# A change to a kernel

A Trainium2 kernel in raw Bass. Each change is traced through the code before it is run; then its result is given, and at the end why.

## The inputs

From the reference program:

~~~python
D_MODEL = 2048
BATCH = 1
SEQ = 256
DEPTH = 1
A_HEADS = 16
A_KV_HEADS = 4
A_HEAD_DIM = 64
A_GROUP = A_HEADS // A_KV_HEADS
WINDOW = 128
A_BLOCK = 128
A_Q_WIDTH = A_HEADS * A_HEAD_DIM
A_KV_WIDTH = A_KV_HEADS * A_HEAD_DIM
N_BUCKETS = 32
MAX_DISTANCE = 128
B_HEADS = 4
B_KEY_DIM = 128
B_VAL_DIM = 256
B_QK_WIDTH = B_HEADS * B_KEY_DIM
B_V_WIDTH = B_HEADS * B_VAL_DIM
B_GATE_RANK = 16
B_GATE_TAU = 16.0
B_CHUNK = 64
D_FF = -(-(8 * D_MODEL) // (3 * 256)) * 256
EPS = 1e-6
NEG_INF = -1e30
IN_SPLITS = (A_Q_WIDTH, A_KV_WIDTH, A_KV_WIDTH,
             B_QK_WIDTH, B_QK_WIDTH, B_V_WIDTH, B_GATE_RANK, B_V_WIDTH,
             D_MODEL, D_MODEL)
IN_WIDTH = sum(IN_SPLITS)
CHUNK = 64
Q_BLOCK = 128
ROPE_THETA = 500000.0
N_MEM = 256
MLA_HEADS = 8
MLA_NOPE = 128
MLA_ROPE = 64
MLA_V = 128
MLA_Q_LORA = 512
MLA_KV_LORA = 256
DSA_HEADS = 8
DSA_HEAD_DIM = 128
DSA_ROT = DSA_HEAD_DIM // 4
IDX_HEADS = 16
IDX_DIM = 64
IDX_ROT = IDX_DIM // 4
TOPK_MAX = 256
X_HEADS = 4
def setup_inputs(seed=0):
    out = dict(first_inputs(seed))
    for name, value in second_inputs(seed + 1).items():
        if name != "x":
            out[name + "_2"] = value
    return out
def setup_inputs(seed=0):
    import zlib
    import numpy as np
    out = dict(_drawn_inputs(seed))
    spreads = {}
    factors = {'sinks': 4.952,
     'gla_norm_g': 3.458,
     'g_cq_2': 8.0,
     'g_ckv_2': 8.0,
     'g_cross_2': 8.0,
     'g_mem_2': 8.0,
     'g_mlp_2': 9.563,
     'g_final_2': 7.934}
    for name, (base, spread) in spreads.items():
        noise = np.random.default_rng([zlib.crc32(name.encode()), seed]).standard_normal(out[name].shape)
        drawn = base * np.exp(spread * noise) if base else spread * noise
        out[name] = __import__('jax').numpy.asarray(drawn.astype(out[name].dtype))
    for name, factor in factors.items():
        out[name] = (out[name] * factor).astype(out[name].dtype)
    return out
~~~

## The kernel

This version passes the check below. Parts that the changes do not touch are left out, as marked.

~~~python
from contextlib import ExitStack
import numpy as np
import concourse.bass as bass
from concourse import mybir
F32 = mybir.dt.float32
F32R = mybir.dt.float32r
I32 = mybir.dt.int32
ALU = mybir.AluOpType
ACT = mybir.ActivationFunctionType
X = mybir.AxisListType.X
P = 128
SEQ, D = 256, 2048
NT = SEQ // P
DC = D // P
# ... lines 15 to 22 left out
G_HEADS, G_KEY, G_VAL, G_RANK, CHUNK = 4, 128, 256, 16, 64
MID = P // 2
M_HEADS, M_NOPE, M_ROPE, M_VAL = 8, 128, 64, 128
S_HEADS, S_DIM, S_ROT = 8, 128, 32
# ... lines 27 to 32 left out
C_HEADS, C_DIM = 4, 128
# ... lines 34 to 37 left out
NEAR, FAR, START, EARLY = "near", "far", "start", "early"
def sevens(n, plans, home=NEAR, ring=((), ()), sums="pool", lhs="hT", by="pool"):
    return dict(n=n, plans=plans, home=home, ring=ring, sums=sums, lhs=lhs, by=by)
# ... lines 41 to 44 left out
SIG_B = sevens((3,), ("0011S01S01S01",), home=EARLY, ring=((0, 1, 2),), sums="dve", lhs="xT", by="dve")
# ... lines 46 to 65 left out
IN1_OBG = IN1_GLOW + G_RANK
IN1_GA = IN1_OBG + G_HEADS * G_VAL
IN1_GB = IN1_GA + D
# ... lines 69 to 76 left out
def constants():
# ... lines 78 to 86 left out
    half = M_ROPE // 2
# ... lines 88 to 99 left out
TRANSPOSES = {
# ... lines 101 to 149 left out
def attention_slots(kind):
    a, n = GROUP0[kind], NGROUPS[kind]
    slots = []
# ... lines 153 to 162 left out
def make_block(w, k0, kc, c0, n, lhs, l0, evac, arg=0, needs=(), turn=0):
    return dict(w=w, k0=k0, kc=kc, c0=c0, n=n, lhs=lhs, l0=l0, evac=evac, arg=arg, needs=needs, norm=NORM_OF.get(w), ahead=0, turn=turn,
                own=False)
# ... lines 166 to 170 left out
def block_pair(w, k0, kc, c0, needs, turn, plan, group, between={}, to=None):
    what, arg = to or ("add", c0)
    b = [make_block(w, k0, kc, c0 + 512 * j, 512, group["lhs"], 0, what, arg + 512 * j, needs, turn) for j in range(2)]
    if to:
        for x in b:
            x["own"] = True
    plain = [k for k in range(kc // CK) if not 1 <= k <= group["n"]]
    k, q, out, part, tiles = [0, 0], 0, [], 0, 0
    for x in plan:
        if x == "S":
            assert min(k) >= 1 and max(k) < len(plain)
            at = [n for n, y in enumerate(out) if y[0] in ("tile", "seven")]
            out[at[-1]:at[-1]] = [("half", h, q, group) for h in range(2)]
            i = at[-2] + (out[at[-2]][0] == "seven")
            out[i:i] = [("summed", sum(y[0] == "tile" for y in out[i:]), q, group)]
            out.append(("seven", b[0], b[1], q, group))
            q += 1
            continue
        j = int(x)
        out.append(("tile", dict(b[1], ahead=1) if j and k[0] < len(plain) else b[j], plain[k[j]]))
        k[j] += 1
        out += between.get(tiles, ())
        tiles += 1
        if q == group["n"] and part < 4:
            out.append(("shared_to", b[0], b[1], group) if to else ("shared", c0, part, group))
            part += 4 if to else 1
        if k[j] == len(plain):
            out.append(("evac", b[j], (0, 1)))
    assert k == [len(plain)] * 2 and q == group["n"], (plan, k, q)
    return out, [("shared", c0, p, group) for p in range(part, 4)]
def both(name):
    return [("T", name, t) for t in range(NT)]
def weave(dense, slots, every):
    out, slots, n, given = [], list(slots), 0, 0
    for s in dense:
        out.append(s)
        if s[0] == "tile":
            n += 1
            if n >= every * (given + 1) and slots:
                out += slots.pop(0)
                given += 1
    for s in slots:
        out += s
    return out
def tile_apart(s):
    return [("part", s[1], s[2], t) for t in range(NT)]
def weave_before_lower(dense, slots):
    out, slots = [], list(slots)
# ... lines 219 to 246 left out
    return dict(n=plan["n"][half], summed=max(plan["n"]), l0=first, home=plan["home"], ring=plan["ring"][half], sums=plan["sums"],
                lhs=plan["lhs"], by=plan["by"], clear=None)
# ... lines 249 to 252 left out
def schedule():
    S = []
    w = lambda c0, n, evac, arg=0, needs=(): block_steps("w_in", 0, DC, c0, n, "xT", 0, evac, arg, needs)
    T = lambda j, t: ("T", f"x{j}", t)
    ssq = lambda n, j: [("ssq", n, j, t) for t in range(NT)]
    roots = lambda n: [("rstd", n, t) for t in range(NT)]
    first = w(0, 512, "qkva", 0, {0: "x0a", 1: "x0b", 2: "x1", 4: "x2", 6: "x3"})
    part = lambda k, t: ("part", first[0][1], k, t)
    S += [("warm", 0), ("gain_T",), T("0a", 0), ("lead",), ("warm", 1), T("0a", 1), ("lead",), part(0, 0), part(0, 1)]
    S += [T("0b", 0), T("0b", 1), ("lead",), part(1, 0), T(1, 0), part(1, 1), T(1, 1), ("lead",)]
    S += [part(2, 0), T(2, 0), part(2, 1), T(2, 1), ("lead",), ("lead",)]
    g = group_of(QKV, 0, 0, DC)
    S += weave(first[3:], [[T(3, 0)] + ssq(1, 0), [T(3, 1)] + ssq(1, 1), ssq(1, 2), ssq(1, 3) + roots(1), [("h_sums", g, 0)]], 1)
# ... lines 266 to 276 stand in the diff
              [("gate_decay",)], both("gq"), [("gate_keys",)], both("gk")]
    slots += [[("state", h)] for h in (0, 2)]
    slots += [[("gla_att", t), ("gla_gain", t)] for t in range(NT)]
    slots += [[("gla_out", 0, 0)], [("gla_out", 0, 2)], [("gla_squares", 0), ("gla_out", 1, 0)], [("gla_root", 0), ("gla_out", 1, 2)]]
# ... lines 281 to 292 stand in the diff
        S += weave(block_steps("w_proj_b", 0, 8, 512 * j, 512, "yT", 8, "merge", 512 * j, ("yb0", "yb1") if not j else ()),
                   [[("h_sums", g[0], 0)] if j == 3 else [], both(f"merged{j - 1}")] if j else [], 1)
    S += [("load_x",), ("gain", 2)]
    merged = tuple(f"merged{j}" for j in range(4))
    one, rest = block_pair("w_out", 0, DC, 0, merged, 0, OUT["plans"][0], g[0], {0: [("h_split", g[0])], 3: both("merged3")})
    two, more = block_pair("w_out", 0, DC, 1024, (), 0, OUT["plans"][1], g[1],
                           {0: rest[:1], 1: rest[1:], 6: pieces_of_norm(2, 0), 8: pieces_of_norm(2, 1), 9: both("u0"), 11: both("u1")})
    assert not more
    S += one + two + pieces_of_norm(2, 2) + pieces_of_norm(2, 3)
    def down(w, k0, turn, units, more, *last):
        needs = (None,) * (6 - len(last)) + last
        g = [group_of(DOWN, half, turn, 24) for half in range(2)]
        one, rest = block_pair(w, k0, 24, 0, needs, turn, DOWN["plans"][0], g[0], {4 - i: both(x) for i, x in enumerate(last[::-1])})
# ... lines 306 to 324 left out
    dense = []
# ... lines 326 to 329 left out
    dense = []
# ... lines 331 to 338 left out
    slots = [[], [], []] + [both(f"iq{j}") for j in range(2)] + [both("ik")]
# ... lines 340 to 345 left out
    dense = []
    for j in range(4):
        dense += block_steps("w_out_2", 0, 8, 512 * j, 512, "xT", 0, "add", 512 * j, () if j else ("a0", "a1"))
    slots = [both("sq0") + both("sk0")] + [both("sq1") + both("sk1")] + attention_slots("S") + [both("s0"), both("s1")]
# ... lines 350 to 362 left out
    values = values[:-2] + tile_apart(values[-2]) + values[-1:] + [("lead",)]
# ... lines 364 to 388 left out
    for t in range(NT):
        S += [("part", last, k, t) for k in range(8 - LEAD, 8)]
        S += [("evac", last, (t,)), ("ssq", 7, 3, t), ("rstd", 7, t)]
        S += [s for j in (0, 2, 1, 3) for s in (("scaled", 7, j, t), ("store", 7, j, t))]
    return number(S)
def hidden_needs(name, n):
    return (None,) * (n - 1) + (name,)
UNIT_STEPS = ("T", "probs_T", "bias_row", "gate_z", "gate_sum", "gate_decay", "state", "gla_att",
# ... lines 397 to 403 stand in the diff
        at = dict(c, nth=seen.get(kind, 0))
        seen[kind] = at["nth"] + 1
        if kind in ("tile", "part"):
            b, k = s[1], s[2]
            if isinstance(b["needs"], dict):
                name = b["needs"].get(k)
# ... lines 410 to 414 left out
            c["lead"] += kind == "tile"
# ... lines 416 to 428 left out
        elif kind == "seven":
            q, group = s[3], s[4]
            own = q not in group["ring"]
# ... lines 432 to 451 left out
        elif kind == "shared":
            at["added"] = c["added"]
            c["added"] += s[2] == 3
            if s[2] == 3:
                for j in range(2):
                    wrote["shared", s[1] // 512 + j] = c["added"]
        elif kind == "sums_back":
            c["back"] += 1
        elif kind == "x_sums":
            at["x_split"] = max(wrote[f"u{j}", 1] for j in range(2))
        elif kind == "evac":
# ... lines 463 to 468 stand in the diff
            c["block"] += 1 in s[2]
            c["hidden"] += 2 * (what == "relu2")
        elif kind == "ssq":
            at["added"] = wrote.get(("shared", s[2]))
            at["block"] = wrote.get(("add", 512 * s[2], s[3]))
            c["squares"] += 2 if s[1] == 3 else 1
        elif kind == "gained":
            at["added"] = wrote.get(("shared", s[2]))
            at["block"] = wrote.get(("add", 512 * s[2], s[3]))
            at["u3"] = wrote.get(("u3", 1))
            wrote["norm"] = s[1]
            wrote["gained", s[2], s[3]] = c["gained"]
# ... lines 481 to 512 left out
            assert c["lead"] == c["tile"] + LEAD
# ... lines 514 to 533 left out
def build(nc, t_in, out):
    SCHEDULE, TILES, LAST_UNIT, SHAPES, LANDED, SEVENTHS = schedule()
    ctx = ExitStack()
    with ctx:
        def sem(name):
            return ctx.enter_context(nc.semaphore(name))
# ... lines 540 to 549 left out
        stat = put("stat", [P, 128])
        sums = put("sums", [P, 9, NT, 4])
# ... lines 552 to 563 left out
        def arena(name, shape, at, dt=F32):
            return put(name, shape, dt, at=ARENA + int(at * K))
        unwanted = arena("unwanted", [P, 512], 104.5, mybir.dt.bfloat16)
        sigB = put("sigB", [P, NT, D], at=X0)
        sigA = arena("sigA", [P, NT, D], 0)
        obg = arena("obg", [P, NT, 1024], 16)
        gain_rows = arena("gain_rows", [DC, P], 16)
        gain_T = arena("gain_T", [P, DC], 18)
        qkva = arena("qkva", [P, NT, 1536], 24)
# ... lines 573 to 575 left out
        still = arena("still", [P, COLS], SH, F32R)
# ... lines 577 to 611 left out
        N, M = max(DOWN["n"]), max(REST_GLU["n"] + REST_RELU["n"])
# ... lines 613 to 672 left out
        acc = [[ctx.enter_context(nc.psum_tensor(f"acc{p}{t}", [P, 512], F32)) for t in range(NT)] for p in range(2)]
# ... lines 674 to 684 left out
        acc_free = [[sem(f"acc{p}{t}_free") for t in range(NT)] for p in range(2)]
        unit_done = sem("unit_done")
        unit_hi = sem("unit_hi")
        unit_free = [sem(f"unit{i}_free") for i in range(2)]
# ... lines 689 to 707 left out
        squares = sem("squares")
        gained = sem("gained")
# ... lines 710 to 713 left out
        result_ready = [sem("result01_ready"), sem("result23_ready")]
        z_exp, z_log = sem("z_exp"), sem("z_log")
        la_ready = sem("la_ready")
        decay_exp = sem("decay_exp")
        gq_ready, gk_ready = sem("gq_ready"), sem("gk_ready")
        obg_tanh = sem("obg_tanh")
# ... lines 720 to 726 stand in the diff
        sums_kept, sums_back, shared_added = sem("sums_kept"), sem("sums_back"), sem("shared_added")
        b_summed, b_hi_split = sem("b_summed"), sem("b_hi_split")
        b_lo_split, shared_read, seven_done = sem("b_lo_split"), sem("shared_read"), sem("seven_done")
        angles_ready, trig_ready = sem("angles_ready"), sem("trig_ready")
        roped = {k: sem(f"roped_{k}") for k in ("idx", "kr", "mq", "dsa")}
        c_squares, c_normed = sem("c_squares"), sem("c_normed")
# ... lines 733 to 740 left out
        def block_read(eng, b, t):
            eng.wait_ge(acc_free[b % 2][t], b // 2 + 1)
# ... lines 743 to 757 left out
        def norm_known(eng, norm, root):
            if norm is not None:
                eng.wait_ge(rstd_ready, root + 1)
        BLOCK = {}
        for s, at in SCHEDULE:
# ... lines 763 to 769 left out
        def piece(name, i, t, norm):
            src, col, width, _, _, _, _ = TRANSPOSES[name]
# ... lines 772 to 799 left out
        def attention(kind):
            if kind == "A":
                return s1, p1, pT1, A_DIM ** -0.5, A_DIM
            scale = {"M": (M_NOPE + M_ROPE) ** -0.5, "S": S_DIM ** -0.5, "C": C_DIM ** -0.5}[kind]
# ... lines 804 to 817 left out
        def left(b, nth, t):
            what, arg, n, ac = b["evac"], b["arg"], b["n"], acc[nth % 2][t]
            to = BUF[what][:, t, arg:arg + n]
            if what == "qkva" and arg < A_HEADS * A_DIM:
                return [(to.rearrange("p (r g d) -> p g r d", r=4, g=2), ac[:].rearrange("p (g r d) -> p g r d", r=4, g=2))]
            if what == "mq":
                heads = ac[:, 0:n].rearrange("p (i d) -> p i d", i=2)
                return [(to[:, 0:256].rearrange("p (i d) -> p i d", i=2), heads[:, :, 0:M_NOPE]),
# ... lines 826 to 832 stand in the diff
        def by_heads(v):
            return v.rearrange("p (g r d) -> p g r d", g=2, r=4)
        def like(b, v):
            return by_heads(v) if b["evac"] == "qkva" else v
        def outputs(kind, t, h, dv):
            to = {"A": qkva, "M": mout, "S": dsa, "C": cqo}[kind]
            return to[:, t, 0:NHEADS[kind] * dv].rearrange("p (i v) -> p i v", v=dv)[:, two_heads(kind, h), :]
# ... lines 840 to 863 left out
        def group_landed(eng, s, at):
            i = at["seven_tile"]
            for h in range(2):
                if s[2] in s[3]["ring"]:
                    eng.wait_ge(w_landed[(i + h) % RING], 16 * LANDED[i + h])
                else:
                    eng.wait_ge(s_landed[h], 16 * (at["places"] + 1))
# ... lines 871 to 876 left out
        block = ctx.enter_context(nc.Block())
        @block.sync
        def _(sp):
# ... lines 880 to 887 left out
            for s, at in SCHEDULE:
# ... lines 889 to 905 left out
                elif s[0] == "seven":
                    b, q, group = s[1], s[3], s[4]
                    r = (b["k0"] + (q + 1) * CK) * P
                    own = q not in group["ring"]
                    if own:
                        sp.wait_ge(lo_split, i - RING + 1)
                        sp.wait_ge(b_summed, 2 * at["seven"])
# ... lines 913 to 949 left out
        def _(pool):
# ... lines 951 to 966 left out
            def rstd(c0, n):
# ... lines 968 to 970 left out
                pool.tensor_tensor(v, v, stat[:, 100:100 + n], ALU.pow).then_inc(rstd_ready, 1)
            def rotate(which, t):
                v, half = heads_view(which, t)
# ... lines 974 to 997 left out
            def b_sums(T, m0, p0, q, r):
                k, m = SEVEN_AT[q], 2 * (m0 + q)
                B = seven_weights(q)
# ... lines 1001 to 1004 left out
            for s, at in SCHEDULE:
                if s[0] == "ssq" and s[1:] == (1, 0, 0):
                    pool.wait_ge(tile_done, 3)
                    pool.dma_start(relb[0:32, :], t_in["rel_bias"]).then_inc(small_in, 16)
                    pool.dma_start(gup[0:G_RANK, :], t_in["w_gate_up"]).then_inc(small_in, 16)
                    pool.dma_start(gup[G_RANK:G_RANK + 1, :], t_in["b_gate"]).then_inc(small_in, 16)
# ... lines 1011 to 1014 left out
                elif s[0] == "gain":
# ... lines 1016 to 1018 left out
                    elif n != 4:
                        pool.wait_ge(gained, at["gained"])
# ... lines 1021 to 1028 left out
                elif s[0] == "gained":
# ... lines 1030 to 1035 left out
                    if n == 3:
                        pool.wait_ge(squares, at["squares"])
                    else:
                        block_read(pool, at["block"], t)
                    if at["added"]:
                        pool.wait_ge(shared_added, at["added"])
                    if n == 2 and j < 2:
                        pool.wait_ge(seven_done, at["seven"])
                    g = gain4 if n == 3 else gain
                    src = u if n == 3 else x_sb
                    pool.tensor_tensor(u[:, t, c], src[:, t, c], g[:, c], ALU.mult).then_inc(gained, 1)
# ... lines 1047 to 1071 left out
                    pool.tensor_tensor(gla[:, t, 0:512], gla[:, t, 0:512], eb[:, t, :], ALU.mult).then_inc(gq_ready, 1)
                elif s[0] == "gate_keys":
                    units_read(pool, LAST_UNIT["gate_sum", 1])
                    for t in range(NT):
                        pool.tensor_tensor(gla[:, t, 512:1024], gla[:, t, 512:1024], enb[:, t, :], ALU.mult).then_inc(
                            gk_ready, 1)
                elif s[0] == "evac" and s[1]["evac"] in ("sigA", "sigB"):
# ... lines 1079 to 1085 stand in the diff
                        pool.tensor_scalar(v, v, 0.5, 0.5, ALU.mult, ALU.add).then_inc(sig_ready, 1)
                elif s[0] == "gla_gain":
                    t = s[1]
                    for arg in (0, 384, 704):
                        block_read(pool, BLOCK["obg", arg], t)
                    v = obg[:, t, :].rearrange("p (h v) -> p h v", h=G_HEADS)
                    pool.tensor_tensor(v, v, glag[:].unsqueeze(1).broadcast_to([P, G_HEADS, G_VAL]), ALU.mult).then_inc(obg_gained, 1)
                elif s[0] == "gla_root":
                    rstd(50 + G_HEADS * s[1], G_HEADS)
                elif s[0] == "evac" and s[1]["evac"] == "merge":
                    j = s[1]["arg"] // 512
                    for t in range(NT):
# ... lines 1098 to 1100 left out
                        pool.tensor_tensor(sigA[:, t, c], sigA[:, t, c], sigB[:, t, c], ALU.add).then_inc(
# ... lines 1102 to 1115 left out
                elif s[0] == "x_split":
                    pool.wait_ge(a_lo_split, at["sums"] + 1)
                    for i, v in enumerate((a_sum_hi, a_sum_lo)):
                        pool.dma_start(keep_sums[i], v[:].bitcast(F32).rearrange("p j i q -> p (j i q)")).then_inc(sums_kept, 16)
                elif s[0] == "h_sums" and s[1]["by"] == "pool":
# ... lines 1121 to 1123 left out
                    pool.wait_ge(seven_done, at["seven"] + 1)
                    if at["kept"]:
                        pool.wait_ge(sums_kept, 32 * at["kept"])
                    input_sums(LHS[group["lhs"]], group["l0"], group["summed"], home["whole"], home["sum"])
                elif s[0] == "sums_back":
                    pool.wait_ge(seven_done, at["seven"] + 1)
                    for i, v in enumerate((a_sum_hi, a_sum_lo)):
                        pool.dma_start(v[:].bitcast(F32).rearrange("p j i q -> p (j i q)"), keep_sums[i]).then_inc(sums_back, 16)
                elif s[0] == "summed" and s[3]["sums"] == "pool":
# ... lines 1133 to 1135 left out
                    pool.wait_ge(x_summed, at["sums"])
                    if s[2] == 0 and s[3]["clear"]:
                        pool.wait_ge(tile_done, s[3]["clear"])
                    B = group_weights(s, at)
                    pool.tensor_tensor(home["b_sum"][:, 0:2], B[:, 2:4], B[:, 0:4:2], ALU.subtract).then_inc(b_summed, 1)
                elif s[0] in ("swiglu_up", "relu2_up"):
                    _, n = loop_of(s)
                    pool.wait_ge(unit_done, at["unit"])
# ... lines 1144 to 1168 left out
        def _(act):
# ... lines 1170 to 1177 left out
            def lead(i):
# ... lines 1179 to 1192 left out
            def hidden_hi(c, t, unit):
                act.wait_ge(unit_done, unit)
# ... lines 1195 to 1201 left out
            for s, at in SCHEDULE:
                U, B = at["unit"], at["block"]
                if s[0] == "lead" or s[0] == "tile":
# ... lines 1205 to 1208 left out
                elif s[0] == "half":
                    h, m, home = s[1], at["seven"], HOME[s[3]["home"]]
                    act.wait_ge(b_summed, 2 * m + h + 1)
                    if h == 0:
                        act.wait_ge(seven_done, m + 1)
                        act.wait_ge(a_lo_split, at["sums"])
                    act.activation(home["b_hi"][:, 2 * h:2 * h + 2], home["b_sum"][:, 2 * h:2 * h + 2], ACT.Copy).then_inc(b_hi_split, 1)
                elif s[0] == "shared" and s[2] == 0:
                    to = HOME[s[3]["home"]]["shared"]
                    act.wait_ge(seven_done, at["seven"] + 1)
                    if at["added"]:
                        act.wait_ge(shared_added, at["added"])
                    act.activation(to[:, 0], psS[:].rearrange("p i k -> p (i k)"), ACT.Copy).then_inc(p1_copied, 1)
                elif s[0] == "shared_to":
                    act.wait_ge(seven_done, at["seven"] + 1)
                    act.activation(own_view(s[1], 0), like(s[1], psS[:].rearrange("p i k -> p (i k)")), ACT.Copy).then_inc(p1_copied, 1)
                elif s[0] == "x_split":
                    act.wait_ge(x_summed, at["sums"] + 1)
                    act.activation(a_sum_hi[:], a_sum[:], ACT.Copy).then_inc(a_hi_split, 1)
                elif s[0] == "h_split":
                    home, v = HOME[s[1]["home"]], slice(0, s[1]["summed"])
                    act.wait_ge(x_summed, at["sums"] + 1)
                    act.activation(home["hi"][:, :, v], home["sum"][:, :, v], ACT.Copy).then_inc(a_hi_split, 1)
                elif s[0] == "scaled" and s[2] < 2:
                    _, n, j, t = s
                    c = slice(512 * j, 512 * j + 512)
                    act.wait_ge(rstd_ready, at["root"] + 1)
                    act.wait_ge(gained, at["gained"] + 1)
                    act.activation(u[:, t, c], u[:, t, c], ACT.Copy, scale=stat[:, 4 * n + t:4 * n + t + 1]).then_inc(
                        result_ready[0], 1)
                elif s[0] == "gain_T":
                    act.wait_ge(gain_turned, 1)
                    act.activation(gain_T[:], psO[:, 0, 0:DC], ACT.Copy).then_inc(gain_T_ready, 1)
                elif s[0] == "ssq":
# ... lines 1243 to 1250 left out
                    if at["added"]:
                        act.wait_ge(shared_added, at["added"])
                    src = mem_sb if n == 0 else x_sb
                    if at["squares"]:
                        act.wait_ge(squares, at["squares"])
                    act.activation(unwanted[:], src[:, t, c], ACT.Square, accum_out=sums[:, n, t, j:j + 1]).then_inc(squares, 1)
                    if n == 3:
                        act.wait_ge(x_gained, 2 * j + t + 1)
                        act.wait_ge(squares, at["squares"] + 1)
                        act.activation(unwanted[:], u[:, t, c], ACT.Square, accum_out=sums[:, 8, t, j:j + 1]).then_inc(
                            squares, 1)
                elif s[0] == "T":
# ... lines 1263 to 1272 left out
                    elif mode == "gain":
                        act.wait_ge(gain_T_ready, 1)
                        act.wait_ge(unit_done, U + 1)
                        for c in range(i0, i0 + n):
                            ins = act.activation(LHS[dst][0][:, c, t * P:(t + 1) * P], bank[U % 2][:, (c - i0) * P:(c - i0 + 1) * P],
                                                 ACT.Copy, scale=gain_T[:, c:c + 1])
                        ins.then_inc(unit_hi, 1)
                    elif mode == "act":
                        act.wait_ge(unit_done, U + 1)
                        scale = G_KEY ** -0.5 if name == "gq" else 1.0
                        act.activation(DST[dst][0:w, i0:i0 + n, t * P:(t + 1) * P], turned(name, U % 2, w, n),
                                       ACT.Copy, scale=scale).then_inc(unit_free[U % 2], 1)
                elif s[0] == "evac":
                    b, what, arg, n = B, s[1]["evac"], s[1]["arg"], s[1]["n"]
                    last = at["tile"] - 1
                    ac = acc[b % 2]
# ... lines 1289 to 1297 stand in the diff
                    elif what == "ckv":
                        acc_ready(act, b, 0, last)
                        norm_known(act, 0, at["root"])
                        act.activation(ckv[:, arg // 512, 0, arg % 512:arg % 512 + n], ac[0][:, 0:n], ACT.Copy, scale=over_rms(0, 0)).then_inc(
                            acc_free[b % 2][0], 1)
                    elif what in BUF and 0 in s[2]:
                        acc_ready(act, b, 0, last)
                        norm_known(act, s[1]["norm"], at["root"])
                        for to, src in left(s[1], b, 0):
                            ins = act.activation(to, src, ACT.Copy, scale=over_rms(s[1]["norm"], 0))
                        ins.then_inc(acc_free[b % 2][0], 1)
                    elif what == "obg":
                        skip = G_RANK if arg == 0 else 0
                        for t in range(NT):
# ... lines 1312 to 1315 left out
                            act.activation(obg[:, t, arg:arg + n - skip], ac[t][:, skip:n], ACT.Tanh,
                                           scale=stat[:, 6 + t:7 + t]).then_inc(
                                obg_tanh, 1)
                    elif what in ("silu", "relu2"):
                        for t in range(NT):
                            acc_ready(act, b, t, last)
                            norm_known(act, s[1]["norm"], at["root"])
                            act.activation(sil[:, t, :] if what == "silu" else hb[:, arg, t, :], ac[t][:],
                                           ACT.Silu if what == "silu" else ACT.Relu,
                                           scale=over_rms(s[1]["norm"], t)).then_inc(acc_free[b % 2][t], 1)
                    elif what in ("sigA", "sigB"):
# ... lines 1327 to 1329 left out
                        for t in range(NT):
                            acc_ready(act, b, t, last)
                            act.activation(buf[:, t, arg:arg + 512], ac[t][:], ACT.Tanh, scale=stat[:, 6 + t:7 + t]).then_inc(
# ... lines 1333 to 1361 left out
                elif s[0] == "gate_sum":
# ... lines 1363 to 1365 left out
                    act.activation(enb[:, t, :], bank[U % 2][:], ACT.Exp, scale=-1.0).then_inc(unit_free[U % 2], 1)
# ... lines 1367 to 1372 left out
                elif s[0] == "gla_squares":
                    t = s[1]
                    units_read(act, U - 1)
                    for h in range(G_HEADS):
                        junk = (eb, enb)[t][:, h // 2, 256 * (h % 2):256 * (h % 2) + 256]
                        act.activation(junk, gla[:, t, 256 * h:256 * h + 256], ACT.Square,
                                       accum_out=stat[:, 50 + 4 * t + h:51 + 4 * t + h]).then_inc(head_squares, 1)
# ... lines 1380 to 1383 left out
                elif s[0] == "idx":
# ... lines 1385 to 1389 left out
                    act.activation(rel[:, n % 2, :, 0:nk], bank[U % 2][:].rearrange("p (i k) -> p i k", i=2)[:, :, 0:nk],
                                   ACT.Relu, scale=1.0 / 32).then_inc(unit_free[U % 2], 1)
                elif s[0] == "c_squares":
                    for i, (c0, n) in enumerate(((0, 512), (512, 256))):
                        for t in range(NT):
                            block_read(act, BLOCK["c", 0], t)
                            block_read(act, BLOCK["c", 416], t)
                            act.activation(mkv[:, t, c0:c0 + n], c_sb[:, t, c0:c0 + n], ACT.Square,
                                           accum_out=stat[:, 66 + 2 * i + t:67 + 2 * i + t]).then_inc(c_squares, 1)
                elif s[0] in ("swiglu_up", "relu2_up"):
# ... lines 1400 to 1408 left out
                    def activated(b, r, more=0):
                        for t in range(NT):
                            act.wait_ge(acc_free[(B + b) % 2][t], (B + b) // 2 + 1 + more + r)
                            v = whole(glu, b, t)
                            act.activation(v, v, ACT.Silu if glu else ACT.Relu, scale=over_rms(2 if glu else 6, t)).then_inc(
                                silu_done if glu else relu_done, 1)
                    def squared(b, r, more=0):
                        for t in range(NT):
                            v = hb[:, b, t, :]
                            act.wait_ge(relu_done, at["relus"] + 2 * b + t + 1 + more * 4 + r * 4)
# ... lines 1419 to 1422 left out
                    def body(r, turns, first):
                        for k in range(16):
# ... lines 1425 to 1436 left out
                            if k == SEVEN_AT[-1] + 2:
                                act.wait_ge(seven_done, m0 + SEVENS + 1 + r * SEVENS)
                                if glu:
                                    act.wait_ge(acc_free[(B + 1) % 2][0], (B + 1) // 2 + r)
# ... lines 1441 to 1451 left out
        def _(pe):
# ... lines 1453 to 1459 left out
            def dense_tile(i, p, free, lhs, l0, kc, n, first, last, more=0, ts=(0, 1)):
                pe.wait_ge(lo_split, i + 1 + more)
                for t in ts:
                    if first and free is not None:
                        pe.wait_ge(acc_free[p][t], free)
# ... lines 1465 to 1503 left out
            def source_ready(name, t, at):
                src, col, w, _, _, _, _ = TRANSPOSES[name]
                if src == "mem":
                    pe.wait_ge(mem_gained, 2 * (col // 512) + t + 1)
                elif src == "x":
# ... lines 1509 to 1512 left out
                    else:
                        pe.wait_ge(x_in[col // 512], 16)
                elif src == "u":
                    pe.wait_ge(gained, at["gained"] + 1)
                elif name[:3] == "glu":
                    block_read(pe, at["block"] - 1, t)
                elif name[:4] == "relu":
                    pe.wait_ge(h2_ready, at["hidden"] - (4 if name in ("relu3", "relu5") else 2) + t + 1)
# ... lines 1521 to 1530 left out
                elif src == "merged":
                    pe.wait_ge(merged_ready, 2 * (col // 512) + t + 1)
# ... lines 1533 to 1567 left out
            for s, at in SCHEDULE:
                U, B = at["unit"], at["block"]
# ... lines 1570 to 1730 left out
                elif s[0] in ("swiglu_up", "relu2_up"):
# ... lines 1732 to 1736 left out
                    def hidden(b, t):
                        transpose_pieces(t, [hb[:, b, t, c * P:(c + 1) * P] for c in range(4)])
                    G0 = at["group"]
                    pe.wait_ge(a_lo_split, at["sums"])
                    def body(r, turns, first):
                        for k, (b, pair, seven) in enumerate(PAIRS):
                            p, free = (B + b) % 2, (B + b) // 2 + r
                            if seven == 0:
                                q = SEVEN_AT.index(k)
                                if first and q == 0 and at["back"]:
                                    pe.wait_ge(sums_back, 32 * at["back"])
# ... lines 1748 to 1759 left out
                        if glu and turns:
                            pe.wait_ge(shared_read, G0 + 2 + r)
                            for t in range(NT):
                                pe.wait_ge(acc_free[(B + 1) % 2][t], (B + 1) // 2 + r)
# ... lines 1764 to 1766 left out
        def _(dve):
# ... lines 1768 to 1772 left out
            def lead(i):
# ... lines 1774 to 1798 left out
            for i, s in enumerate((b_lo_split, b_lo_split, shared_read, seven_done)):
                dve.memset(stat[:, 120 + i:121 + i], 1.0).then_inc(s, 1)
# ... lines 1801 to 1810 left out
            for s, at in SCHEDULE:
                U, B = at["unit"], at["block"]
                if s[0] == "lead" or s[0] == "tile" and "lower later" not in s[3:]:
# ... lines 1814 to 1816 left out
                elif s[0] == "ssq":
                    _, n, j, t = s
                    c = slice(512 * j, 512 * j + 512)
                    if n == 3:
# ... lines 1821 to 1823 left out
                        if at["added"]:
                            dve.wait_ge(shared_added, at["added"])
# ... lines 1826 to 1828 left out
                elif s[0] == "rstd":
                    n, t = s[1], s[2]
                    c = 4 * n + t if n != 3 else 12 + 2 * t
                    dve.wait_ge(squares, at["squares"])
# ... lines 1833 to 1840 left out
                elif s[0] == "half_rms":
                    dve.wait_ge(rstd_ready, at["root"])
                    dve.tensor_scalar(stat[:, 6:8], stat[:, 4:6], 0.5, None, ALU.mult).then_inc(half_known, 1)
                elif s[0] == "norm_x":
                    _, j, t = s
                    v = x_sb[:, t, 512 * j:512 * j + 512]
                    dve.wait_ge(squares, at["squares"])
# ... lines 1848 to 1850 left out
                elif s[0] == "scaled":
# ... lines 1852 to 1856 left out
                    dve.wait_ge(rstd_ready, at["root"] + 1)
                    if j == 2:
                        dve.wait_ge(gained, at["gained"] + 1)
# ... lines 1860 to 1865 left out
                elif s[0] == "T":
                    name, t = s[1], s[2]
                    _, _, w, n, dst, i0, mode = TRANSPOSES[name]
                    if mode == "split":
                        dve.wait_ge(unit_hi, at["split"] + 1)
                        lo(name, U % 2, w, n, LHS[dst], i0, t)
                    elif mode == "halves":
                        dve.wait_ge(unit_hi, at["split"] + 1)
# ... lines 1874 to 1878 left out
                    elif mode == "gain":
                        dve.wait_ge(unit_hi, at["split"] + 1)
# ... lines 1881 to 1893 left out
                elif s[0] == "evac":
                    b, what, arg, n = B, s[1]["evac"], s[1]["arg"], s[1]["n"]
                    last = at["tile"] - 1
                    ac = acc[b % 2]
                    if s[1]["own"]:
                        dve.wait_ge(shared_read, at["group"] + 1)
# ... lines 1900 to 1906 stand in the diff
                        dve.tensor_scalar(ckv[:, arg // 512, 1, arg % 512:arg % 512 + n], ac[1][:, 0:n], over_rms(0, 1), None, ALU.mult).then_inc(
                            acc_free[b % 2][1], 1)
                    elif what in BUF and 1 in s[2]:
                        acc_ready(dve, b, 1, last)
                        norm_known(dve, s[1]["norm"], at["root"])
                        for to, src in left(s[1], b, 1):
                            ins = dve.tensor_scalar(to, src, over_rms(s[1]["norm"], 1), None, ALU.mult)
                        ins.then_inc(acc_free[b % 2][1], 1)
# ... lines 1915 to 1921 stand in the diff
                    elif what in ("gate_a", "merge"):
                        c = slice(arg, arg + 512)
                        if arg == 0:
                            dve.wait_ge(sig_ready, 16)
                        for t in range(NT):
                            acc_ready(dve, b, t, last)
                            sig = sigA if what == "gate_a" else sigB
                            dve.tensor_tensor(sig[:, t, c], sig[:, t, c], ac[t][:], ALU.mult).then_inc(acc_free[b % 2][t], 1)
                    elif what == "relu2":
                        for t in range(NT):
                            block_read(dve, b, t)
                            v = hb[:, arg, t, :]
                            dve.tensor_tensor(v, v, v, ALU.mult).then_inc(h2_ready, 1)
                    elif what == "glu":
                        for t in range(NT):
# ... lines 1937 to 1939 left out
                            dve.scalar_tensor_tensor(out=hb[:, 0, t, :], in0=ac[t][:], scalar=over_rms(2, t), in1=sil[:, t, :],
                                                     op0=ALU.mult, op1=ALU.mult).then_inc(acc_free[b % 2][t], 1)
                    elif what == "add":
# ... lines 1943 to 1946 left out
                        for t in s[2]:
                            acc_ready(dve, b, t, last)
                            v = x_sb[:, t, arg:arg + 512]
                            dve.tensor_tensor(v, v, ac[t][:], ALU.add).then_inc(acc_free[b % 2][t], 1)
# ... lines 1951 to 1953 left out
                elif s[0] == "summed":
                    m, sum_ = at["seven"], HOME[s[3]["home"]]["b_sum"]
                    B = group_weights(s, at)
                    if s[3]["sums"] == "dve":
                        group_landed(dve, s, at)
                        dve.wait_ge(x_summed, at["sums"])
# ... lines 1960 to 1971 left out
                elif s[0] == "shared":
                    _, c0, part, group = s
# ... lines 1974 to 1986 left out
                    else:
# ... lines 1988 to 1994 left out
                        else:
                            dve.tensor_tensor(x_(1, 1), x_(1, 1), to[:, 0], ALU.add).then_inc(shared_added, 1)
                            dve.wait_ge(shared_added, at["added"] + 1)
# ... lines 1998 to 2005 left out
                elif s[0] == "x_split":
                    dve.wait_ge(a_hi_split, at["sums"] + 1)
                    dve.tensor_tensor(a_sum_lo[:], a_sum[:], a_sum_hi[:].bitcast(F32), ALU.subtract).then_inc(a_lo_split, 1)
                elif s[0] == "h_sums" and s[1]["by"] == "dve":
# ... lines 2010 to 2012 left out
                    dve.wait_ge(seven_done, at["seven"] + 1)
# ... lines 2014 to 2020 left out
                elif s[0] == "h_split":
                    home, v = HOME[s[1]["home"]], slice(0, s[1]["summed"])
                    dve.wait_ge(a_hi_split, at["sums"] + 1)
                    dve.tensor_tensor(home["lo"][:, :, v], home["sum"][:, :, v], home["hi"][:, :, v].bitcast(F32),
                                      ALU.subtract).then_inc(a_lo_split, 1)
                elif s[0] == "scores":
                    g = s[1]
                    kind, t, h, nk = GROUPS[g]
                    sb_, _, _, scale, _ = attention(kind)
# ... lines 2030 to 2054 left out
                elif s[0] == "output":
# ... lines 2056 to 2063 left out
                    dve.tensor_tensor(outputs(kind, t, h, dv), out_bank(kind, g)[:, :, 0:dv],
                                      stat[:, 118:120].unsqueeze(2).broadcast_to([P, 2, dv]), ALU.mult).then_inc(out_done, 1)
# ... lines 2066 to 2163 left out
                elif s[0] == "c_norm":
                    dve.wait_ge(rstd_ready, at["c_root"] + 1)
                    dve.wait_ge(gcq_in, 32)
                    for i, (c0, n) in enumerate(((0, 512), (512, 256))):
                        for t in range(NT):
                            v = c_sb[:, t, c0:c0 + n]
                            dve.scalar_tensor_tensor(out=v, in0=v, scalar=stat[:, 66 + 2 * i + t:67 + 2 * i + t],
                                                     in1=gcq[:, c0:c0 + n], op0=ALU.mult, op1=ALU.mult).then_inc(c_normed, 1)
                elif s[0] in ("swiglu_up", "relu2_up"):
                    glu, n = loop_of(s)
                    T, m0, S0, own = at["tile"], at["seven"], at["split"], steps[0]
# ... lines 2175 to 2259 left out
~~~

## The check

Each version is built for the chip and then run in the instruction-level simulator with its race detector on. The run must end, and the outputs must be finite and agree with the reference within bounds. A version can fail by a data race, a semaphore race, a deadlock, NaN or inf, wrong values, a read of memory that it has not written, or a refusal by the build. The simulator fills memory that was never written with NaN and refuses most reads of bytes that still belong to an earlier tile.

## Change 1, to the kernel above

~~~diff
--- before.py
+++ after.py
@@ -266,11 +266,12 @@
     S += [("half_rms",)]
     S += block_pair("w_in", 0, DC, 512, (), 0, QKV["plans"][0], g, {1: [("bias_row",), ("h_split", g)]}, ("qkva", 512))[0]
     dense = []
+    output_gate = [w(IN1_OBG + c0 - skip, n + skip, "obg", c0) for c0, n, skip in ((0, 384, G_RANK), (384, 320, 0), (704, 320, 0))]
+    dense += output_gate[0]
     for j in range(4):
         dense += w(1536 + 512 * j, 512, "gla", 512 * j)
-    for c0, n, skip in ((0, 384, G_RANK), (384, 320, 0), (704, 320, 0)):
-        dense += w(IN1_OBG + c0 - skip, n + skip, "obg", c0)
-    for j in range(4):
+    dense += output_gate[1] + output_gate[2]
+    for j in range(2):
         dense += w(IN1_GA + 512 * j, 512, "sigA", 512 * j)
     slots = [both(f"aq{j}") for j in range(2)] + [both("ak")] + attention_slots("A")
     slots += [both("glow"), [("gate_z", 0), ("gate_z", 1)], [], [("gate_log",)], [], [("gate_sum", 0)], [("gate_sum", 1)],
@@ -281,12 +282,9 @@
     slots += [[("gla_norm", 0), ("gla_squares", 1)], [("gla_root", 1)], [("gla_norm", 1)]]
     slots += [both("ya0"), both("ya1"), both("yb0"), both("yb1")]
     g = group_of(SIG_B, 0, 0, DC)
-    turns = [i for i, s in enumerate(dense) if s[0] == "tile"]
-    half = turns[7 * 8]
-    woven = weave(dense[:half], slots[:28], 2) + weave(dense[half:], slots[28:] + [[("h_sums", g, 0)]], 1.4)
-    S += woven
-    for j in range(2):
-        S += block_pair("w_in", 0, DC, IN1_GB + 1024 * j, (), 0, SIG_B["plans"][0], g, {} if j else {1: [("h_split", g)]}, ("sigB", 1024 * j))[0]
+    S += weave(dense, slots + [[("h_sums", g, 0)]], 1.38)
+    for i, (c0, name) in enumerate(((IN1_GA + 1024, "sigA"), (IN1_GB, "sigB"), (IN1_GB + 1024, "sigB"))):
+        S += block_pair("w_in", 0, DC, c0, (), 0, SIG_B["plans"][0], g, {} if i else {1: [("h_split", g)]}, (name, 1024 * (i != 1)))[0]
     g = [group_of(OUT, half, 0, DC) for half in range(2)]
     for j in range(4):
         S += block_steps("w_proj_a", 0, 8, 512 * j, 512, "yT", 0, "gate_a", 512 * j, ("ya0", "ya1") if not j else ())
@@ -397,7 +395,7 @@
               "gla_out", "idx")
 def number(steps):
     out, shapes, wrote, seen, apart, sevenths, held = [], {}, {}, {}, set(), {}, {}
-    c = dict(tile=0, lead=0, block=0, unit=0, split=0, hidden=0, seven=0, places=0, group=0, added=0, kept=0, back=0, after=2, relus=0, silus=0, sums=0, squares=0, root=0, gained=0, owned=0)
+    c = dict(tile=0, lead=0, block=0, unit=0, split=0, hidden=0, seven=0, places=0, group=0, added=0, kept=0, back=0, after=2, relus=0, silus=0, sums=0, squares=0, root=0, gained=0, owned=0, sigs=0, gates=0)
     ahead = 0
     for s in steps:
         kind = s[0]
@@ -463,6 +461,8 @@
             what = s[1]["evac"]
             at["group"] = c["group"]
             c["owned"] += 2 * (what == "qkva" and s[1]["own"])
+            c["sigs"] += 2 * (what != "qkva" and s[1]["own"])
+            c["gates"] += 2 * (what == "obg")
             at["root"] = wrote.get(("root", 1))
             for t in s[2]:
                 wrote[what, s[1]["arg"], t] = c["block"]
@@ -720,7 +720,7 @@
         head_squares = sem("head_squares")
         obg_gained, ob_ready = sem("obg_gained"), sem("ob_ready")
         sig_ready, merged_ready = sem("sig_ready"), sem("merged_ready")
-        own_added, sig_b_tanh = sem("own_added"), sem("sig_b_tanh")
+        own_added, sig_tanh = sem("own_added"), sem("sig_tanh")
         h2_ready = sem("h2_ready")
         silu_done, relu_done, p1_copied = sem("silu_done"), sem("relu_done"), sem("p1_copied")
         x_summed, a_hi_split, a_lo_split = sem("x_summed"), sem("a_hi_split"), sem("a_lo_split")
@@ -826,7 +826,7 @@
                         (to[:, 256:384].rearrange("p (i d) -> p i d", i=2), heads[:, :, M_NOPE:])]
             return [(to, ac[:, 0:n])]
         def own_view(b, t):
-            to = sigB[:, t, b["arg"]:b["arg"] + 512] if b["evac"] == "sigB" else qkva[:, t, b["arg"]:b["arg"] + 512]
+            to = {"sigA": sigA, "sigB": sigB, "qkva": qkva}[b["evac"]][:, t, b["arg"]:b["arg"] + 512]
             if b["evac"] == "qkva" and b["arg"] < A_HEADS * A_DIM:
                 return to.rearrange("p (r g d) -> p g r d", r=4, g=2)
             return by_heads(to) if b["evac"] == "qkva" else to
@@ -1079,7 +1079,7 @@
                     buf, col = (sigA if s[1]["evac"] == "sigA" else sigB), s[1]["arg"]
                     for t in range(NT):
                         if s[1]["own"]:
-                            pool.wait_ge(sig_b_tanh, 2 * (col // 512) + t + 1)
+                            pool.wait_ge(sig_tanh, at["sigs"] + t + 1)
                         else:
                             block_read(pool, at["block"], t)
                         v = buf[:, t, col:col + 512]
@@ -1289,9 +1289,9 @@
                     if s[1]["own"]:
                         for t in range(NT):
                             v = own_view(s[1], t)
-                            if what == "sigB":
+                            if what != "qkva":
                                 block_read(act, at["block"], t)
-                                act.activation(v, v, ACT.Tanh, scale=stat[:, 6 + t:7 + t]).then_inc(sig_b_tanh, 1)
+                                act.activation(v, v, ACT.Tanh, scale=stat[:, 6 + t:7 + t]).then_inc(sig_tanh, 1)
                             else:
                                 act.wait_ge(own_added, at["owned"] + t + 1)
                                 act.activation(v, v, ACT.Copy, scale=over_rms(s[1]["norm"], t)).then_inc(acc_free[b % 2][t], 1)
@@ -1900,7 +1900,7 @@
                         for t in range(NT):
                             acc_ready(dve, b, t, last)
                             v = own_view(s[1], t)
-                            dve.tensor_tensor(v, v, like(s[1], ac[t][:]), ALU.add).then_inc(acc_free[b % 2][t] if what == "sigB" else own_added, 1)
+                            dve.tensor_tensor(v, v, like(s[1], ac[t][:]), ALU.add).then_inc(acc_free[b % 2][t] if what != "qkva" else own_added, 1)
                     elif what == "ckv":
                         acc_ready(dve, b, 1, last)
                         norm_known(dve, 0, at["root"])
@@ -1915,7 +1915,7 @@
                     elif what == "obg":
                         skip = G_RANK if arg == 0 else 0
                         for t in range(NT):
-                            dve.wait_ge(obg_tanh, 2 * (b - BLOCK["obg", 0]) + t + 1)
+                            dve.wait_ge(obg_tanh, at["gates"] + t + 1)
                             v = obg[:, t, arg:arg + n - skip]
                             dve.scalar_tensor_tensor(out=v, in0=v, scalar=1.0, in1=ac[t][:, skip:n], op0=ALU.add,
                                                      op1=ALU.mult).then_inc(acc_free[b % 2][t], 1)
~~~

### Trace

1. The diff, in order.
 - schedule(): the first obg block moves ahead of the four gla blocks. obg blocks 2 and 3 follow them, and plain sigA blocks fall from four to two. This touches acc banks, obg, gla, sigA and the block numbers.
 - weave: two weaves (pace 2, then 1.4) become one at 1.38. sigA columns 1024.. become a block_pair using psS, the EARLY home and the ring.
 - number(): counters sigs and gates are added.
 - sig_b_tanh is renamed sig_tanh.
 - own_view gains sigA.
 - Pool evac: the wait becomes at["sigs"]+t+1. ACT evac: the test becomes != "qkva". DVE evac: the same test picks the semaphore. DVE obg: the wait becomes at["gates"]+t+1.

2. Block coverage. The dense blocks are obg 0, gla 0..3, obg 384, obg 704, sigA 0 and sigA 512. The pair loop gives i=0: c0 = IN1_GA+1024, name sigA, arg 1024*(True)=1024. For i=1: IN1_GB, sigB, arg 0. For i=2: IN1_GB+1024, sigB, arg 1024. block_pair adds 512*j to both column and arg, so sigA 1024/1536 and sigB 0/512/1024/1536 are each written once, from the right weight columns. The obg columns use the same tuples as before.

3. sig_ready. DVE waits for 16 at gate_a arg 0. Pool increments once per block and t: two plain sigA blocks give 4, and six own blocks give 12. The total is 16, and all come before the gate_a steps. The final value is met and not overshot.

4. Do the new counters read the value before or after their own increment? `at = dict(c, nth=...)` copies c at the top of the step, and `c["sigs"] += ...` comes later in the evac branch and does not rewrite at. The own evacs therefore see sigs 0, 2, 4, 6, 8, 10.
 - First (sigA 1024): Pool waits 1 for t=0 and 2 for t=1. ACT's first two Tanh increments give exactly 1 and 2.
 - Middle (sigB 512, the fourth): the waits are 7 and 8.
 - Last: 11 and 12.
 - All increments come from ACT in schedule order, so only one sequence can meet each wait.
 The old formula 2*(col//512) would have asked for 5 and 6 at sigA 1024; it has been replaced.

5. gates. The obg evacs see 0, 2, 4, and ACT increments obg_tanh once per t. The waits are 1,2; 3,4; 5,6. The old form 2*(b-BLOCK["obg",0]) would now count the four gla blocks between and ask for 11, which never arrives in time. The new form removes that. The gla evacs do not touch obg_tanh.

6. Own path for sigA. After seven_done, ACT's shared_to writes own_view(b,0) = sigA[:,0,arg:arg+512]. DVE's own evac waits shared_read and acc_ready, adds acc in place and increments acc_free. ACT's block_read waits for that acc_free, applies Tanh and increments sig_tanh, and Pool then applies 0.5x+0.5. The operands are SBUF plus one PSUM input on DVE, SBUF on Pool and fp32 throughout, all legal. The own branch is tested before the plain branches on ACT and DVE, and like() leaves sigA unarranged. The rest of shared_to is in left-out lines and cannot be checked.

7. Is a PSUM bank released too early? The own evac on sigA increments acc_free through `what != "qkva"` on DVE, and ACT increments only sig_tanh. That is one increment per block and t, as block_read's b//2+1 requires. Had sigA taken own_added, a count would be missing; it does not.

8. EARLY home. h_sums is still the last slot, after the yb transposes, so its order against the GLA units is unchanged. h_split is issued only in pair i=0, and the hi and lo sums then serve three pairs from the same xT. xT is not rewritten before the yT work begins. EARLY was already used while sigA was full and sigB was being filled, so a sigA destination in its place adds no overlap of those two. Some of the waits inside h_sums are left out.

9. Early obg writes. obg sits at 16..24 KiB of the arena, and gain_rows (at 16) and gain_T (at 18) share it. Could the first obg evac, now right after the QKV pair, strike them while they are read? gain_T is read by ACT for the x transposes. The obg Tanh is later on ACT's in-order queue, behind acc_ready for tiles whose xT input those reads produced. DVE's part of those transposes also precedes the xT lo values that the matmuls use. gain_rows was consumed before gain_turned, on which gain_T depends. The qkva buffer starts at 24, just past obg's 8 KiB. Other arena buffers lie in left-out lines; earlier, obg was filled from tile 40, about when attention was finishing.

10. Weave trips. Each block has 8 tiles (the old cut was 7*8), so dense has 72 tiles, with slot i placed at the first tile ≥ 1.38i. The evacs follow tiles 8 (obg0), 16, 24, 32, 40 (gla), 48, 56 (obg), 64 and 72 (sigA). Let A be the number of attention slots, whose function is left out. The fixed slots number 30 with h_sums. With 16 groups, A is about 18.
 - glow is slot 4+A = 22, tile 31; its evac was after tile 8.
 - gate_decay is slot 29, tile 41. The q columns were evacuated after 16, the k columns after 24 and the values after 32 and 40.
 - state slots are later still.
 All sources precede their uses.

11. gla_gain now comes too early: it is slot 35, tile 49, while obg 704 is evacuated after tile 56. Pool executes `block_read(pool, BLOCK["obg", arg], t)` and blocks there. Is that a cycle? The obg 704 evac needs PE tiles, ACT Tanh and DVE. Between tile 49 and 56 those queues hold gla_att, gla_out (slots 37..40) and gla_squares. These need PE units, ACT and DVE, not Pool's result. Pool's gla_root 0 in slot 40 merely queues behind. The first clear consumer, DVE's gla_norm 0, is slot 23+A = 41, tile 57, after the obg 704 evac in DVE's order. At A=20 it is tile 60. Only A ≤ 17 would put it at tile 56 ahead of that evac. The old placing (glow after the obg0 evac at tile 40, pace 2) needs A ≥ 17, so the margin is narrow but probably present. BLOCK is filled from the whole schedule, so the forward reference resolves.

12. Does Pool's multiply race with obg writes? It waits for all three obg blocks' DVE increments for its t, and DVE's product is the last write before it. obg_gained then orders onward readers. acc_free at b//2+1 for those blocks is reached only by DVE's obg evac. Ordered.

13. Leads. weave keeps dense order and every tile, and the block_pair lead bookkeeping is the same code with one more pair and two fewer plain blocks. The ring covers all three sevenths (0,1,2), so no own place is needed. The LANDED numbers are recomputed by number().

14. Weighing. The counters, coverage and in-place chain close on printed lines. The riskiest new access is Pool's gla_gain read of obg, issued before the last obg block is evacuated. It is closed by the block_read over (0, 384, 704), with gla_norm falling after that evac on the likely slot count. The remaining doubt is the unseen part of shared_to, the arena neighbours of obg, and A. The forecast is a pass.

Verdict before the run: it passes the check (chance of passing: 77 in 100).

### Result

The version passed the check. It also gave the right result on a Trainium2 chip.

## Why change 1 passed

A near version deadlocked:

~~~text
DeadlockException: Deadlock detected!
simulate(): machine quiescent with 34 timeline(s) still parked — deadlock:
  core 0 I-20386: parked on SemWait { wait: SyncWait { sync_type: semaphore, id: 173, ant_name: Some("obg_tanh"), wait_mode: sem_ge_imm, wait_value: Some(11), wait_reg: None }, receive_overhead_ns: 7 }
  core 0 I-2131: parked on SemWait { wait: SyncWait { sync_type: semaphore, id: 110, ant_name: Some("acc00_free"), wait_mode: sem_ge_imm, wait_value: Some(5), wait_reg: None }, receive_overhead_ns: 8 }
[cut]
~~~

From that version to this one:

~~~diff
--- before.py
+++ after.py
@@ -396,5 +396,5 @@
 def number(steps):
     out, shapes, wrote, seen, apart, sevenths, held = [], {}, {}, {}, set(), {}, {}
-    c = dict(tile=0, lead=0, block=0, unit=0, split=0, hidden=0, seven=0, places=0, group=0, added=0, kept=0, back=0, after=2, relus=0, silus=0, sums=0, squares=0, root=0, gained=0, owned=0, sigs=0)
+    c = dict(tile=0, lead=0, block=0, unit=0, split=0, hidden=0, seven=0, places=0, group=0, added=0, kept=0, back=0, after=2, relus=0, silus=0, sums=0, squares=0, root=0, gained=0, owned=0, sigs=0, gates=0)
     ahead = 0
     for s in steps:
@@ -463,4 +463,5 @@
             c["owned"] += 2 * (what == "qkva" and s[1]["own"])
             c["sigs"] += 2 * (what != "qkva" and s[1]["own"])
+            c["gates"] += 2 * (what == "obg")
             at["root"] = wrote.get(("root", 1))
             for t in s[2]:
@@ -1915,5 +1916,5 @@
                         skip = G_RANK if arg == 0 else 0
                         for t in range(NT):
-                            dve.wait_ge(obg_tanh, 2 * (b - BLOCK["obg", 0]) + t + 1)
+                            dve.wait_ge(obg_tanh, at["gates"] + t + 1)
                             v = obg[:, t, arg:arg + n - skip]
                             dve.scalar_tensor_tensor(out=v, in0=v, scalar=1.0, in1=ac[t][:, skip:n], op0=ALU.add,
~~~

The easiest break is the DVE wait on `obg_tanh`. The change puts four `gla` blocks between the first and second `obg` blocks, so block distance no longer counts `obg` evacuations. The near version kept `2 * (b - BLOCK["obg", 0]) + t + 1`. For `obg` 384 the distance is 5, so t=0 asks for 11. ACT increments once per `obg` block and t, 6 in the whole run.

The message prints exactly this: `obg_tanh`, wait_value 11, still parked. That DVE step also releases the accumulator, so the other parked wait, `acc00_free` at 5, is likely a wait for that release. The message does not name its engine: it may be PE before it reuses the bank, or Pool's `block_read` in `gla_gain`.

The passing version adds `c["gates"] += 2 * (what == "obg")` and waits `at["gates"] + t + 1`: 1,2, then 3,4, then 5,6. `at` is copied before the increment, so each evacuation sees only earlier ones. In the kernel before the change the three `obg` blocks were consecutive, so the old form gave the same 1 to 6.

Deciding rule, from the code: a wait that counts the increments of one kind of block by a difference of block numbers is right only while the blocks of that kind are adjacent. The sigmoid waits follow the same pattern: `at["sigs"] + t + 1` runs 1 to 12 over six own blocks.

The trace in hindsight. Step 5 decided it: it recounted 1 to 6 and foresaw the stale value 11, which the near run printed. The recount agrees: 16 `sig_ready` increments, 72 tiles, 30 fixed slots, `gla_gain` at tile 49 and `gla_norm` at tile 57 if A is 18.

Step 11 rested on a guess of A and on the unseen body of `gla_norm`; step 6 on the left-out part of `shared_to`; step 8 on the unseen waits of `h_sums`; step 9 on left-out arena neighbours. The pass shows none of these fails in the simulator, and the stated chip run gave the right result, but neither fixes A.

To carry over. When blocks of one kind are moved apart in a schedule, recompute every semaphore wait formed from block-number or column differences, and compare it with the total increments that the semaphore ever gets.
